# A change to a kernel

A Trainium2 kernel in raw Bass. Each change is traced through the code before it is run; then its result is given, and at the end why.

## The inputs

From the reference program:

~~~python
D_MODEL = 1024
BATCH = 1
SEQ = 256
DEPTH = 1
N_RET_HEADS = 8
RET_HEAD_DIM = D_MODEL // N_RET_HEADS
RET_WIDTH = N_RET_HEADS * RET_HEAD_DIM
RET_CHUNK = 128
ROPE_BASE = 10000.0
CONV_WIDTH = D_MODEL
CONV_GROUPS = 8
CONV_K = 3
FFN_HIDDEN = -(-8 * D_MODEL // (3 * 256)) * 256
EPS = 1e-6
N_MOD = 6
IN_SPLITS = [RET_WIDTH, RET_WIDTH, RET_WIDTH, RET_WIDTH,
             CONV_WIDTH, CONV_WIDTH, CONV_WIDTH,
             D_MODEL, D_MODEL]
IN_COLS = sum(IN_SPLITS)
DEPTH_2 = 2
CHUNK = 64
N_MIXERS = 2
N_RWKV = (DEPTH_2 + 1) // 2
N_MLSTM = DEPTH_2 // 2
NEG = -1e30
RW_HEAD = 64
RW_HEADS = D_MODEL // RW_HEAD
LORA_W = 64
LORA_A = 64
LORA_G = 160
RW_SEGS = (D_MODEL, LORA_W, D_MODEL, D_MODEL, LORA_A, LORA_G)
RW_IN = sum(RW_SEGS)
GN_EPS = 64e-5
ML_HEADS = 8
ML_QK = D_MODEL // 2 // ML_HEADS
ML_V = D_MODEL // ML_HEADS
ML_QKW = 2 * ML_HEADS * ML_QK
ML_VW = ML_HEADS * ML_V
ML_IN = ML_QKW + 2 * ML_VW + 2 * ML_HEADS
CONV_W = 4
GATE_CAP = 15.0
def setup_inputs(seed=0):
    out = dict(first_inputs(seed))
    for name, value in second_inputs(seed + 1).items():
        if name != "x":
            out[name + "_2"] = value
    return out
def setup_inputs(seed=0):
    import zlib
    import numpy as np
    out = dict(_drawn_inputs(seed))
    spreads = {}
    factors = {'ada_b': 3.178,
     'norm_mix_g': 8.0,
     'norm_ffn_g': 64.0,
     'final_norm_g': 2.8,
     'rw_w2_2': 8.0,
     'rw_a0_2': 8.0,
     'rw_k_k_2': 46.748,
     'rw_k_a_2': 23.237,
     'rw_gn_w_2': 31.853,
     'rw_gn_b_2': 64.0,
     'ml_conv_b_2': 8.0,
     'ml_b_i_2': 64.0,
     'ml_hn_w_2': 35.489,
     'ret_w_out': 4.312}
    for name, (base, spread) in spreads.items():
        noise = np.random.default_rng([zlib.crc32(name.encode()), seed]).standard_normal(out[name].shape)
        drawn = base * np.exp(spread * noise) if base else spread * noise
        out[name] = __import__('jax').numpy.asarray(drawn.astype(out[name].dtype))
    for name, factor in factors.items():
        out[name] = (out[name] * factor).astype(out[name].dtype)
    return out
~~~

## The kernel

This version passes the check below. Parts that the changes do not touch are left out, as marked.

~~~python
from contextlib import ExitStack
import concourse.bass as bass
import numpy as np
from concourse import mybir
F32 = mybir.dt.float32
F32R = mybir.dt.float32r
I32 = mybir.dt.int32
ALU = mybir.AluOpType
ACT = mybir.ActivationFunctionType
P = 128
D = 1024
T = 256
NF = D // P
PLANE = NF * T
FFN = 2816
NH = FFN // P
EPS = 1e-6
GN_EPS = 64e-5
KAPPA = float(np.exp(-0.5))
CH = 64
LEVELS = 5
CAP = 15.0
RING = 4
KT = 4
COLS = 512
SLOT = KT * COLS
NPLANES = 15
C_ID, C_ONE, C_BLK, C_MASK, C_LVL = 0, 128, 256, 384, 640
C_CAUS = C_LVL + 128 * (LEVELS + 1)
C_FREQ = C_CAUS + P
C_ZERO = C_FREQ + 2
NCONST = C_ZERO + 64
TWO_PI = (6.28125, 0.0019350051879882812, 3.019916050561733e-07)
VECS = [("c", 8), ("c_2", 8), ("ada_b", 48), ("ada_b_2", 96), ("norm_mix_g", 8), ("norm_ffn_g", 8),
# ... lines 35 to 37 left out
VOFF = {}
# ... lines 39 to 42 left out
NVEC = _n
# ... lines 44 to 69 left out
def build(nc, d):
    ctx = ExitStack()
    with ctx:
        def sb(name, shape, dt=F32):
            return ctx.enter_context(nc.sbuf_tensor(name, shape, dt))
        sems = {}
        def S(name):
            if name not in sems:
                sems[name] = ctx.enter_context(nc.semaphore(name))
            return sems[name]
# ... lines 80 to 82 left out
        X = sb("X", [P, NF, T])
        cst = sb("cst", [P, NCONST])
# ... lines 85 to 95 left out
        for first, n in ((0, 1), (1, 1), (2, 1), (3, 1), (4, 1), (5, 1), (2, 3), (5, 3)):
            with ExitStack() as at_plane:
                if first:
                    at_plane.enter_context(nc.sbuf_tensor(f"below{first}_{n}", [P, first, PLANE], F32))
                parts_r[first, n] = at_plane.enter_context(nc.sbuf_tensor(f"parts{first}_{n}", [P, n, PLANE], F32R))
        arena = sb("arena", [P, NPLANES, PLANE])
        acc = [ctx.enter_context(nc.psum_tensor(f"acc{b}", [P, 1024], F32)) for b in range(2)]
        aux = [ctx.enter_context(nc.psum_tensor(f"aux{b}", [P, 512], F32)) for b in range(4)]
        def pl(i):
            return arena[:, i, :].rearrange("p (f t) -> p f t", t=T)
        def plr(i):
            return parts_r[i, 1][:, 0, :].rearrange("p (f t) -> p f t", t=T)
        def bcast(ap, n):
            return ap.rearrange("p (a t) -> p a t", a=1).to_broadcast([ap.shape[0], n, ap.shape[1]])
        def cc(o, n=P):
            return cst[:, o:o + n]
        def V(name, i=0, n=1, rows=P):
            return vec[0:rows, VOFF[name] + i:VOFF[name] + i + n]
        ident, ones, blk = cc(C_ID), cc(C_ONE), cc(C_BLK)
        block = ctx.enter_context(nc.Block())
        acc_jobs, aux_jobs = {}, {}
        def wait_filled(e, kind, name):
            a, n = (acc_jobs, 2) if kind == "acc" else (aux_jobs, 4)
            a = a[name]
            e.wait_ge(S(f"{kind}_filled{a % n}"), a // n + 1)
            return (acc if kind == "acc" else aux)[a % n]
        def drained(kind, name):
            a, n = (acc_jobs, 2) if kind == "acc" else (aux_jobs, 4)
            return S(f"{kind}_drained{a[name] % n}")
        def wait_drained(e, kind, name):
            a, n = (acc_jobs, 2) if kind == "acc" else (aux_jobs, 4)
            a = a[name]
            e.wait_ge(S(f"{kind}_drained{a % n}"), a // n + 1)
# ... lines 129 to 134 left out
        def add_slot(kind, dst, srcs):
            slots.append((kind, dst, srcs))
            return len(slots) - 1
        def landed(e, j):
            n = sum(len(slots[i][2]) for i in range(j % RING, j + 1, RING))
            e.wait_ge(S(f"w_landed{j % RING}"), 16 * n)
        def rows_of(w, k0, n, c0, ncols):
            return (P, 0, n, ncols, w[k0 * P:(k0 + n) * P, c0:c0 + ncols].rearrange("(k p) n -> p k n", p=P))
        def ada_half():
            g, half = len(ada_slots) // 2, len(ada_slots) % 2
            if g < 36:
                w = (d["ada_w"][0], d["ada_w_2"][0], d["ada_w_2"][1])[g // 12]
                ada_slots.append(add_slot("ada", None, [rows_of(w, KT * half, KT, (g % 12) * COLS, COLS)]))
        def ahead(name, n):
            j, n_split = job_last[name], 0
            while j + 1 < min(len(slots), job_last[name] + RING) and n_split < n:
                j += 1
                n_split += slots[j][0] == "split"
            return j
        NO_ADA = ("ga", "gb", "co", "ro", "mo", "wl", "al", "w2", "a2", "gl", "g2", "gt")
        ADA_TWICE = ("fu00", "fu01", "fu10", "fu11")
        N_FIRST = 4
        def ada_sum(g):
            return arena[:, 10, COLS * g:COLS * (g + 1)] if g < N_FIRST else adaacc[:, :]
        A_IN, B_IN = (0, 1), (2, 3)
        HID_HI, HID_LO = 2, 5
        AR = arena[:, 4:6, :].rearrange("p a n -> p (a n)").rearrange("p (f g r t) -> p f g r t", f=NF, g=2, r=2)
        MM = arena[:, 11:15, :].rearrange("p a n -> p (a n)").rearrange("p (h q) -> p h q", q=512)
        TI = arena[:, 2, :].rearrange("p (h t) -> p h t", t=P)
        TT = arena[:, 3, :].rearrange("p (h t) -> p h t", t=P)
        NM = arena[:, 1, 0:1024].rearrange("p (b n) -> p b n", n=512)
        UU = arena[:, 1, 1024:2048].rearrange("p (b n) -> p b n", n=512)
        BTOK, KTOK = arena[:, 9, 0:1024], arena[:, 9, 1024:2048]
        XSA = arena[:, 2, 0:1024]
        SAT = arena[:, 2, 1024:2048]
# ... lines 170 to 176 left out
        gts = arena[0:NF, 8, 0:2048].rearrange("p (b t) -> p b t", t=T)
        dbuf = arena[:, 9, 0:1920].rearrange("p (b t) -> p b t", t=384)
        ebuf = arena[:, 10, 0:1024].rearrange("p (b t) -> p b t", t=T)
        silug = arena[:, 8, :].rearrange("p (b m t) -> p b m t", b=2, t=T)
        prod = arena[:, 9, :].rearrange("p (b m t) -> p b m t", b=2, t=T)
        def hid(base):
            return parts_r[base, 3][:, :, :].rearrange("p a n -> p (a n)")[:, 0:NH * T].rearrange(
                "p (f t) -> p f t", t=T)
        def tok(plane):
            return arena[:, plane, :].rearrange("p (g n) -> p g n", g=2)
        FW = [512] * 5 + [256]
        def level_steps(lv):
            steps = [("u", 0), ("u", 1), ("v", 0), ("u", 2), ("v", 1), ("t", 0), ("u", 3), ("v", 2), ("t", 1),
                     ("v", 3), ("t", 2), ("t", 3)]
            return [st for st in steps if lv < LEVELS or st[0] != "t"]
        @block.tensor
        def _(pe):
            FILLER = 7
            n_used, n_hi_used, n_in, n_h = [0], [0], [0], [0]
            def begin(kind, name):
                jobs, n = (acc_jobs, 2) if kind == "acc" else (aux_jobs, 4)
                a = jobs[name] = len(jobs)
                if a >= n:
                    pe.wait_ge(S(f"{kind}_drained{a % n}"), a // n)
                return (acc if kind == "acc" else aux)[a % n], S(f"{kind}_filled{a % n}"), a // n + 1
            def mm(out, lhsT, rhs, start, stop):
                return pe.matmul(out, lhsT, rhs, start=start, stop=stop, skip_group_check=True)
            def ada_reduce(g):
                ps, filled, _ = begin("aux", f"ada{g}")
                pe.wait_ge(S("ada_summed"), g + 1)
                for m in range(4):
                    last = mm(ps[:, m:m + 1], ada_sum(g)[:, m * P:(m + 1) * P], ones[:, 0:1], m == 0, True)
                last.then_inc(filled, 1)
            def new_input(n=NF):
                base = n_in[0]
                n_in[0] += n
                return lambda k: pe.wait_ge(S("in_ready"), base + k + 1)
            def parts_input():
                base = n_h[0]
                n_h[0] += NF
                return (lambda k: pe.wait_ge(S("h_hi"), base + k + 1)), new_input()
            streamed = []
            def stream(name, w, c0, ncols, nk, x_hi, x_lo, ready=None, tiles=None, srcs=None, reuse=None,
                       before_end=None, filler=0):
                tiles = tiles or [(m * P, P, m) for m in range(ncols // P)]
                todo = []
                if reuse is not None:
                    todo = [(0, nk, reuse)]
                else:
                    for k0 in range(0, nk, KT if ncols > 256 else 8):
                        n = min(KT if ncols > 256 else 8, nk - k0)
                        src = srcs if srcs else [rows_of(w, k0, n, c0, ncols)]
                        todo.append((k0, n, add_slot("split" if x_lo is not None else "raw", None, src)))
                        if name in ADA_TWICE and k0 == 0:
                            ada_half()
                ps, filled, nth = begin("acc", name)
                for i in range(filler):
                    mm(ps[:, 0:T], ones, cst[:, 0:T], True, True)
                after_job[name] = []
                def reduce_ready(before):
                    while 2 * len(streamed) + 1 < len(ada_slots) and ada_slots[2 * len(streamed) + 1] < before:
                        g = len(streamed)
                        streamed.append(g)
                        ada_reduce(g)
                        after_job[name].append(g)
                for k0, n, j in todo:
                    if x_lo is not None:
                        q = len(split_of)
                        split_of.append(j)
                        pe.wait_ge(S("w_hi"), q + 1)
                        w_h, w_l = whi[:, q % 2, :], wlo[:, q % 2, :]
                        if isinstance(ready, tuple):
                            parts = [(w_h, (x_hi,), ready[0]), (w_l, (x_hi,), None), (w_h, (x_lo,), ready[1])]
                        else:
                            parts = [(w_h, (x_hi, x_lo), ready), (w_l, (x_hi,), None)]
                    else:
                        landed(pe, j)
                        parts = [(ring[:, j % RING, :], (x_hi,), ready)]
                    for i, (wt, xs, wait) in enumerate(parts):
                        if i == 1:
                            if len(parts) == 2:
                                n_hi_used[0] += 1
                                last.then_inc(S("w_hi_used"), 1)
                                hi_used.append((S("w_hi_used"), n_hi_used[0]))
                            reduce_ready(j)
                            if before_end and k0 + n == nk:
                                before_end()
                            pe.wait_ge(S("w_split"), q + 1)
                        for i_m, (off, wd, m) in enumerate(tiles):
                            for k in range(n):
                                if wait and i_m == 0:
                                    wait(k0 + k)
                                rows = P if not srcs or k < len(srcs) - 1 else srcs[-1][0]
                                for x in xs:
                                    o = k * ncols + off
                                    last = mm(ps[0:wd, m * T:(m + 1) * T], wt[0:rows, o:o + wd],
                                              x[0:rows, k0 + k, :],
                                              k0 + k == 0 and i == 0 and x is xs[0] and m % 2 == 0,
                                              k0 + k == nk - 1 and i == len(parts) - 1)
                    if k0 + n < nk:
                        n_used[0] += 1
                        last.then_inc(S("w_used"), 1)
                        end = (S("w_used"), n_used[0])
                    else:
                        last.then_inc(filled, 1)
                        end = (filled, nth)
                    if x_lo is not None and len(parts) == 3:
                        hi_used.append(end)
                    if x_lo is not None:
                        used.append(end)
                    else:
                        freed[j] = end
                job_last[name] = max(j for _, _, j in todo)
                reduce_ready(job_last[name])
                if name[0:2] not in NO_ADA:
                    ada_half()
                return todo[-1][2]
            def norm(i, fs=range(NF)):
                if fs[0] == 0:
                    norm_ps[0] = begin("aux", f"norm{i}")[0:2]
                ps, filled = norm_ps[0]
                for f in fs:
                    pe.wait_ge(S("sq_ready"), NF * i + f + 1)
                    last = mm(ps[:, 0:T], ones, pl(14)[:, f, :], f == 0, f == NF - 1)
                if fs[-1] == NF - 1:
                    last.then_inc(filled, 1)
            norm_ps = [None]
            first_half, second_half = range(NF // 2), range(NF // 2, NF)
            def sums(name, sem, lhsT, plane, j):
                ps, filled, _ = begin("aux", f"{name}{j}")
                pe.wait_ge(S(sem), j + 1)
                mm(ps[:, :], lhsT, arena[:, plane, 512 * j:512 * (j + 1)], True, True).then_inc(filled, 1)
            def to_tokens(name, plane, g, b, waits):
                ps, filled, _ = begin("aux", f"{name}{g}{b}")
                waits()
                for m in range(4):
                    last = pe.matmul(ps[:, m * P:(m + 1) * P], pl(plane)[:, 4 * b + m, g * P:(g + 1) * P], ident,
                                     is_transpose=True, start=m == 0, stop=True, skip_group_check=True)
                last.then_inc(filled, 1)
            def ffn(l, wg, cg, wu, cu, wd, next_norm):
                x = (plr(0), plr(1))
                r = parts_input()
                for c, n in enumerate(FW):
                    stream(f"fg{l}{c}", wg, cg + COLS * c, n, NF, *x, ready=r if c == 0 else None,
                           filler=FILLER if c == 0 else 0)
                    stream(f"fu{l}{c}", wu, cu + COLS * c, n, NF, *x)
                r = new_input(NH)
                for c in range(2):
                    stream(f"fd{l}{c}", wd, COLS * c, COLS, NH, hid(HID_HI), hid(HID_LO), ready=r if c == 0 else None,
                           before_end=(lambda: norm(next_norm, first_half)) if c == 1 else None)
                norm(next_norm, second_half)
            def pair(name, w, c0, planes, ready=None, next_norm=None, filler=0):
                for c in range(2):
                    stream(f"{name}{c}", w, c0 + COLS * c, COLS, NF, plr(planes[0]), plr(planes[1]),
                           ready=ready if c == 0 else None, filler=filler if c == 0 else 0,
                           before_end=(lambda: norm(next_norm, first_half)) if next_norm and c == 1 else None)
                if next_norm:
                    norm(next_norm, second_half)
            for half in range(2 * N_FIRST):
                ada_half()
            pe.wait_ge(S("cst_in"), 16)
            for g in range(N_FIRST):
                if g == N_FIRST - 2:
                    norm(0)
                streamed.append(g)
                ada_reduce(g)
            w_in = d["w_in"][0]
            pair("q", w_in, 0, A_IN, parts_input())
            pe.wait_ge(S("cst_in"), 32)
            pair("k", w_in, D, A_IN)
            pair("v", w_in, 2 * D, A_IN)
            pair("g", w_in, 3 * D, A_IN)
            for g in range(2):
                for b in range(2):
                    to_tokens("vt", 4, g, b, lambda: wait_drained(pe, "acc", f"v{b}"))
            pair("b", w_in, 4 * D, A_IN)
            def ret_scores(h):
                ps, filled, _ = begin("aux", f"rs{h}")
                pe.wait_ge(S("roped"), 2)
                mm(ps[:, 0:T], pl(3)[:, h, 0:P], pl(2)[:, h, :], True, True)
                mm(ps[:, T:T + P], pl(3)[:, h, P:T], pl(2)[:, h, P:T], False, True).then_inc(filled, 1)
            def weighted(name, h, w, vplane, sem, n, den):
                ps, filled, _ = begin("aux", f"{name}{h}")
                pe.wait_ge(S(sem), n)
                last = mm(ps[:, 0:T], tok(vplane)[:, 0, h * P:(h + 1) * P], w[:, 0:T], True, False)
                last = mm(ps[:, P:T], tok(vplane)[:, 1, h * P:(h + 1) * P], w[:, T:T + P], False, True)
                if den:
                    last = mm(ps[:, T:2 * T], ones, w[:, 0:T], False, False)
                    last = mm(ps[:, T + P:2 * T], ones, w[:, T:T + P], False, True)
                last.then_inc(filled, 1)
            def ret_y(h):
                if h == 0:
                    for g in range(2):
                        for b in range(2):
                            wait_drained(pe, "aux", f"vt{g}{b}")
                weighted("ry", h, pbuf[:, h % 2, :], 5, "ret_w", h + 1, False)
            ret_scores(0)
            ret_scores(1)
            for n, (c0, nm) in enumerate([(5, "c"), (6, "u")]):
                for c in range(2):
                    stream(f"{nm}{c}", w_in, c0 * D + COLS * c, COLS, NF, plr(0), plr(1))
                    h = 2 * (2 * n + c)
                    ret_y(h)
                    ret_y(h + 1)
                    if h + 2 < NF:
                        ret_scores(h + 2)
                        ret_scores(h + 3)
            stream("ga0", w_in, 7 * D, COLS, NF, plr(0), plr(1))
            for h in range(NF):
                wait_drained(pe, "aux", f"ry{h}")
            for j in range(4):
                sums("rmean", "ry_all", ones, 13, j)
            stream("ga1", w_in, 7 * D + COLS, COLS, NF, plr(0), plr(1))
            for j in range(4):
                sums("rvar", "ret_sq", ones, 14, j)
            pair("gb", w_in, 8 * D, A_IN)
            pair("co", d["conv_w_out"][0], 0, B_IN, parts_input())
            pair("ro", d["ret_w_out"][0], 0, A_IN, parts_input())
            pair("mo", d["mix_w_out"][0], 0, B_IN, new_input(), 1)
            ffn(0, d["ffn_w_gate"][0], 0, d["ffn_w_up"][0], 0, d["ffn_w_down"][0], 2)
            norm(3)
            w_in = d["rw_w_in_2"][0]
            def small(name, w, c0, ncols, x, ready, tiles):
                stream(name, w, c0, ncols, NF, x, None, ready=ready, tiles=tiles)
            small("wl", w_in, D, 64, pl(0), new_input(), [(0, 64, 0)])
            small("al", w_in, 3 * D + 64, 64, pl(1), new_input(), [(0, 64, 0)])
            four = lambda c: [(c * COLS + m * P, P, m) for m in range(4)]
            for nm, src, w, x in (("w2", "wl", d["rw_w2_2"][0], lora[:, 0:1, :]),
                                  ("a2", "al", d["rw_a2_2"][0], lora[:, 1:2, :]),
                                  ("g2", "gl", d["rw_g2_2"][0], lora[:, 2:4, :])):
                if nm == "g2":
                    pair("r", w_in, 0, (0, 1), new_input())
                    pair("kk", w_in, D + 64, (4, 5), new_input())
                    small("gl", w_in, 3 * D + 128, 160, pl(14), new_input(), [(0, P, 0), (P, 32, 1)])
                    for j in range(4):
                        sums("kkn", "kk_sq", blk, 3, j)
                wait_drained(pe, "acc", src)
                if nm == "g2":
                    srcs = [(P, 0, 1, D, w[0:P, :].rearrange("(k p) n -> p k n", k=1)),
                            (32, D, 1, D, w[P:P + 32, :].rearrange("(k p) n -> p k n", k=1))]
                    nk = 2
                else:
                    srcs = [(64, 0, 1, D, w.rearrange("(k p) n -> p k n", k=1))]
                    nk = 1
                j = stream(nm + "0", w, 0, D, nk, x, None, tiles=four(0), srcs=srcs)
                stream(nm + "1", w, 0, D, nk, x, None, tiles=four(1), srcs=srcs, reuse=j)
            for j in range(4):
                sums("bon", "rk_ready", blk, 11, j)
            pair("vv", w_in, 2 * D + 64, (0, 1), new_input())
            for g in range(2):
                for b in range(2):
                    to_tokens("wt", 11, g, b, lambda: wait_drained(pe, "acc", f"vv{b}"))
            rows = [slice(0, 64), slice(64, 128)]
            bh, kh = pl(7), pl(10)
            for g in range(2):
                gs = slice(g * P, (g + 1) * P)
                for h in range(16):
                    f, i = h // 2, h % 2
                    ps, filled, _ = begin("aux", f"m{g}{h}")
                    if h == 0 and g == 0:
                        pe.wait_ge(S("hats"), 8)
                    mm(ps[:, 0:T], bh[rows[i], f, gs], AR[rows[i], f, g, :, :], True, True)
                    mm(ps[:, T:2 * T], kh[rows[i], f, gs], AR[rows[i], f, g, :, :], False, True).then_inc(filled, 1)
                for b in range(4):
                    ps, filled, _ = begin("aux", f"t{g}{b}")
                    pe.wait_ge(S("tt_ready"), (LEVELS + 1) * 4 * g + b + 1)
                    for m in range(4):
                        last = pe.matmul(ps[:, m * P:(m + 1) * P], TT[:, 4 * b + m, :], ident, is_transpose=True,
                                         start=m == 0, stop=True, skip_group_check=True)
                    last.then_inc(filled, 1)
                for nm, src in (("bt", 7), ("kt", 10)):
                    for b in range(2):
                        to_tokens(nm, src, g, b, lambda: None)
                for lv in range(1, LEVELS + 1):
                    for kind, b in level_steps(lv):
# ... lines 452 to 458 left out
                        for m in range(4):
                            o = ps[:, m * P:(m + 1) * P]
                            if kind == "u":
                                last = mm(o, NM[:, n % 2, m * P:(m + 1) * P], TI[:, 4 * b + m, :], m == 0, True)
                            elif kind == "v":
                                last = mm(o, UU[:, n % 2, m * P:(m + 1) * P], TT[:, 4 * b + m, :], m == 0, True)
                            else:
                                last = pe.matmul(o, TT[:, 4 * b + m, :], ident, is_transpose=True, start=m == 0,
                                                 stop=True, skip_group_check=True)
                        last.then_inc(filled, 1)
                yps, yfilled, _ = begin("acc", f"y{g}")
                for c in range(2):
# ... lines 471 to 473 left out
                    for f in range(NF):
                        mm(yps[:, f * P + 64 * c:f * P + 64 * c + 64], state[:, f, :], AR[:, f, g, 1, cs],
                           f % 4 == 0 and c == 0, False)
                    for b in range(2):
# ... lines 478 to 483 left out
                        for m in range(4):
                            f = 4 * b + m
                            mm(ps[cs, m * P:(m + 1) * P], AR[:, f, g, 0, cs], state[:, f, :], m == 0, False)
                            for i in range(2):
                                o = m * P + 64 * i
                                last = mm(ps[cs, o:o + 64], MM[:, 2 * f + i, T + 64 * c:T + 64 * c + 64],
                                          tok(0)[:, g, f * P + 64 * i:f * P + 64 * i + 64], False, True)
                        last.then_inc(filled, 1)
                    for b in range(2):
                        ps, filled, _ = begin("aux", f"sa{n}{b}")
                        wait_drained(pe, "aux", f"x{n}{b}")
                        for m in range(8):
                            h = 8 * b + m
                            last = mm(ps[cs, 64 * m:64 * m + 64], TT[cs, h, cs], XSA[cs, 64 * h:64 * h + 64],
                                      m == 0, True)
                        last.then_inc(filled, 1)
                    for b in range(2):
# ... lines 501 to 506 left out
                        for m in range(4):
                            f = 4 * b + m
                            fs = slice(f * P, (f + 1) * P)
                            mm(ps[:, m * P:(m + 1) * P], BTOK[cs, fs], SAT[cs, fs], m == 0, False)
                            last = mm(ps[:, m * P:(m + 1) * P], KTOK[cs, fs], tok(0)[cs, g, fs], False, True)
                        last.then_inc(filled, 1)
                for h in range(16):
                    f, i = h // 2, h % 2
                    o = yps[rows[i], f * P:(f + 1) * P]
                    mm(o, SAT[:, 64 * h:64 * h + 64], MM[:, h, P:2 * P], False, False)
                    last = mm(o, tok(0)[:, g, 64 * h:64 * h + 64], MM[:, h, 3 * P:4 * P], False, True)
                last.then_inc(yfilled, 1)
            wait_drained(pe, "acc", "y1")
# ... lines 520 to 541 left out
            def ml_num(h):
                if h == 0:
                    for g in range(2):
                        for b in range(2):
                            wait_drained(pe, "aux", f"mt{g}{b}")
                weighted("nd", h, dbuf[:, 3 + h % 2, :], 6, "ml_w", h + 1, True)
            for h in range(NF):
                ps, filled, _ = begin("aux", f"gb{h}")
                mm(ps[:, :], selm[:, h, :], gts[:, 4:6, :].rearrange("p a t -> p (a t)"), True, True)\
                    .then_inc(filled, 1)
                ps, filled, _ = begin("aux", f"ms{h}")
                pe.wait_ge(S("ml_act"), NF)
                rr = rows[h % 2]
                q, k = pl(3)[rr, h // 2, :], pl(3)[rr, 4 + h // 2, :]
                mm(ps[:, 0:T], k[:, 0:P], q, True, True)
                mm(ps[:, T:T + P], k[:, P:T], q[:, P:T], False, True).then_inc(filled, 1)
                if h >= 1:
                    ml_num(h - 1)
            ml_num(NF - 1)
            for j in range(4):
                sums("msq", "ml_sq", ones, 12, j)
            pair("lo", d["ml_w_out_2"][0], 0, A_IN, parts_input(), 6, 2 * FILLER)
            ffn(2, gu[1], 0, gu[1], FFN, d["ffn_w_down_2"][1], 7)
        @block.scalar
        def _(act):
            count = {}
            def do(ins, sig="act_step"):
                count[sig] = count.get(sig, 0) + 1
                last[0] = sig
                ins.then_inc(S(sig), 1)
            last = [None]
            def fence(sig=None):
                act.wait_ge(S(sig or last[0]), count[sig or last[0]])
            f_ = act.activation
            split_at = [0]
            def pump(upto):
                while split_at[0] < len(split_of) and split_of[split_at[0]] <= upto:
                    q = split_at[0]
                    j = split_of[q]
                    _, _, srcs = slots[j]
                    n = sum(s[2] * s[3] for s in srcs)
                    landed(act, j)
                    if q >= 2:
                        act.wait_ge(*hi_used[q - 2])
                        act.wait_ge(S("w_split"), q - 1)
                    f_(whi[:, q % 2, 0:n], ring[:, j % RING, 0:n], ACT.Copy).then_inc(S("w_hi"), 1)
                    split_at[0] += 1
            def job(name):
                pump(ahead(name, 2))
            def drain(kind, name, out, in_, func, last=True, **kw):
                ins = f_(out, in_, func, **kw)
                if last:
                    ins.then_inc(drained(kind, name), 1)
                else:
                    do(ins)
            def drain4(name, plane, c, func):
                job(name)
                ps = wait_filled(act, "acc", name)
                drain("acc", name, arena[:, plane, 1024 * c:1024 * (c + 1)], ps[:, :], func)
            def squares(i, fs):
                if fs[0] == NF // 2 or len(fs) == NF:
                    load_table(ACT.Sqrt)
                for f in fs:
                    if i:
                        act.wait_ge(S("x_ready"), NF * (i - 1) + f + 1)
                    do(f_(pl(14)[:, f, :], X[:, f, :], ACT.Square), "sq_ready")
            def last_pair(name, i):
                job(f"{name}0")
                squares(i, range(NF // 2))
                job(f"{name}1")
                squares(i, range(NF // 2, NF))
            def norm(i):
                ps = wait_filled(act, "aux", f"norm{i}")
                drain("aux", f"norm{i}", rs[:, :], ps[:, 0:T], ACT.Sqrt, scale=1.0 / D, bias=EPS)
            scaled = [0]
            def shift(l, which, val, planes, sig="h_hi"):
                for f in range(NF):
                    act.wait_ge(S("h_scaled"), NF * scaled[0] + f + 1)
                    out = plr(planes[0])[:, f, :] if planes else pl(val)[:, f, :]
                    do(f_(out, pl(val)[:, f, :], ACT.Identity,
                          bias=mods[:, l, 24 * which + f:24 * which + f + 1]), sig)
                scaled[0] += 1
            def highs(plane, val):
                for f in range(NF):
                    n_val[0] += 1
                    act.wait_ge(S("val_ready"), n_val[0])
                    do(f_(plr(plane)[:, f, :], pl(val)[:, f, :], ACT.Copy), "h_hi")
            n_val = [0]
            def load_table(func):
                do(f_(tiny[:, :], cst[:, C_ONE:C_ONE + 1], func))
            def head_inverse(name, plane, scale, eps):
                for j in range(4):
                    ps = wait_filled(act, "aux", f"{name}{j}")
                    drain("aux", f"{name}{j}", arena[:, plane, 512 * j:512 * (j + 1)], ps[:, :], ACT.Ln,
                          scale=scale, bias=eps)
                for j in range(4):
                    act.wait_ge(drained("aux", f"{name}{j}"), aux_jobs[f"{name}{j}"] // 4 + 1)
                    quarter = arena[:, plane, 512 * j:512 * (j + 1)]
                    do(f_(quarter, quarter, ACT.Exp, scale=-0.5), "head_inv")
            def ffn(l, i):
                for c, n in enumerate(FW):
                    job(f"fg{l}{c}")
                    ps = wait_filled(act, "acc", f"fg{l}{c}")
                    if c >= 2:
                        act.wait_ge(S("prod_ready"), len(FW) * l + c - 1)
                    drain("acc", f"fg{l}{c}", silug[:, c % 2, 0:n // P, :].rearrange("p m t -> p (m t)"),
                          ps[:, 0:2 * n], ACT.Silu)
                    job(f"fu{l}{c}")
                last_pair(f"fd{l}", i)
            act.dma_start(posi, d["positions"].partition_broadcast(P)).then_inc(S("pos_in"), 16)
            act.wait_ge(S("vec_in"), 16)
            do(f_(silu_c[:, :], vec[:, 0:16], ACT.Silu), "c_ready")
            act.wait_ge(S("cst_in"), 16)
            act.wait_ge(S("x_in"), 16)
            squares(0, range(NF))
            norm(0)
            pump(2 * N_FIRST + 1)
            shift(0, 0, 13, A_IN)
            act.wait_ge(S("angles"), 2)
            do(f_(sinb, sinb, ACT.Sin), "trig")
            do(f_(cosb, cosb, ACT.Sin), "trig")
            act.dma_start(arena[:, 11:13, :].rearrange("p a n -> p (a n)")[:, 0:NF * 384], d["dec"])\
                .then_inc(S("dec_in"), 16)
            for nm, plane, func in (("q", 2, ACT.Copy), ("k", 3, ACT.Copy), ("v", 4, ACT.Copy), ("g", 6, ACT.Silu),
                                    ("b", 7, ACT.Copy)):
                for c in range(2):
                    drain4(f"{nm}{c}", plane, c, func)
            def tokens(name, g, b, dst):
                ps = wait_filled(act, "aux", f"{name}{g}{b}")
                drain("aux", f"{name}{g}{b}", dst[:, 512 * b:512 * (b + 1)], ps[:, :], ACT.Copy)
            def ret_drain(h):
                ps = wait_filled(act, "aux", f"ry{h}")
                drain("aux", f"ry{h}", pl(13)[:, h, :], ps[:, 0:T], ACT.Copy)
            for n in range(4):
                if n < 2:
                    drain4(f"c{n}", 8, n, ACT.Copy)
                else:
                    job(f"u{n - 2}")
                ret_drain(2 * n)
                ret_drain(2 * n + 1)
            drain4("ga0", 9, 0, ACT.Sigmoid)
            for j in range(4):
                act.wait_ge(S("ret_c"), j + 1)
                do(f_(arena[:, 14, 512 * j:512 * (j + 1)], arena[:, 13, 512 * j:512 * (j + 1)], ACT.Square), "ret_sq")
            drain4("ga1", 9, 1, ACT.Sigmoid)
            load_table(ACT.Ln)
            head_inverse("rvar", 14, 1.0 / P, EPS)
            drain4("gb0", 10, 0, ACT.Sigmoid)
            job("gb1")
            highs(2, 7)
            drain4("gb1", 10, 1, ACT.Sigmoid)
            highs(0, 6)
            for nm in ("co", "ro"):
                for c in range(2):
                    job(f"{nm}{c}")
            last_pair("mo", 1)
            norm(1)
            shift(0, 1, 13, A_IN)
            ffn(0, 2)
            norm(2)
            squares(3, range(NF))
            norm(3)
            shift(1, 0, 2, None, "h_whole")
            for nm, rws, b, func in (("wl", 64, 0, ACT.Tanh), ("al", 64, 1, ACT.Copy)):
                job(nm)
                ps = wait_filled(act, "acc", nm)
                drain("acc", nm, lora[0:rws, b, :], ps[0:rws, 0:T], func)
            for nm, bias, plane in (("w2", "rw_w0_2", 6), ("a2", "rw_a0_2", 7)):
                for c in range(2):
                    job(f"{nm}{c}")
                    ps = wait_filled(act, "acc", f"{nm}{c}")
                    for m in range(4):
# ... lines 714 to 718 left out
            for j in range(4):
                act.wait_ge(S("kk_raw"), 2 * j + 2)
                do(f_(arena[:, 3, 512 * j:512 * (j + 1)], arena[:, 2, 512 * j:512 * (j + 1)], ACT.Square), "kk_sq")
            job("gl")
            ps = wait_filled(act, "acc", "gl")
            do(f_(lora[:, 2, :], ps[:, 0:T], ACT.Sigmoid))
# ... lines 725 to 747 left out
            def turn(name, g, b):
                ps = wait_filled(act, "aux", name)
                drain("aux", name, TI[:, 4 * b:4 * b + 4, :].rearrange("p h t -> p (h t)"), ps[:, :], ACT.Copy)
# ... lines 751 to 847 left out
        def _(dve):
            count = {}
            def do(ins, sig="dve_step"):
                count[sig] = count.get(sig, 0) + 1
                last[0] = sig
                ins.then_inc(S(sig), 1)
                return count[sig]
            last = [None]
            def fence(sig=None):
                dve.wait_ge(S(sig or last[0]), count[sig or last[0]])
# ... lines 858 to 861 left out
            def pump(upto):
                while at[0] <= min(upto, len(slots) - 1):
                    j = at[0]
                    kind, _, srcs = slots[j]
                    if kind == "split":
                        q = n_split[0]
                        n = sum(s[2] * s[3] for s in srcs)
                        dve.wait_ge(S("w_hi"), q + 1)
                        if q >= 2:
                            dve.wait_ge(*used[q - 2])
                        tt(wlo[:, q % 2, 0:n], ring[:, j % RING, 0:n], whi[:, q % 2, 0:n].bitcast(F32),
                           ALU.subtract).then_inc(S("w_split"), 1)
                        freed[j] = (S("w_split"), q + 1)
                        n_split[0] += 1
                    elif kind == "ada":
                        g, half = n_ada[0] // 2, n_ada[0] % 2
                        cs = silu_c[:, (0 if g < 12 else 8) + KT * half:][:, 0:KT]
                        if g == 0 and half == 0:
                            dve.wait_ge(S("c_ready"), 1)
                        landed(dve, j)
                        if half == 0 and g > N_FIRST:
                            wait_filled(dve, "aux", f"ada{g - 1}")
                        for k in range(KT):
                            w = ring[:, j % RING, k * COLS:(k + 1) * COLS]
                            if half == 0 and k == 0:
                                last_ada[0] = (S("dve_step"), do(ts(ada_sum(g), w, cs[:, 0:1], None, ALU.mult)))
                                continue
                            dve.wait_ge(*last_ada[0])
                            sig = "dve_step" if k < KT - 1 else ("ada_half", "ada_summed")[half]
                            n = do(stt(out=ada_sum(g), in0=w, scalar=cs[:, k:k + 1], in1=ada_sum(g),
                                       op0=ALU.mult, op1=ALU.add), sig)
                            last_ada[0] = (S(sig), n)
                        freed[j] = last_ada[0]
                        n_ada[0] += 1
                    at[0] += 1
            last_ada = [None]
            def ada_finish(g):
                ps = wait_filled(dve, "aux", f"ada{g}")
                l, c = g // 12, 4 * (g % 12)
                b = V("ada_b", c, 4) if l == 0 else V("ada_b_2", 48 * (l - 1) + c, 4)
                tt(mods[:, l, c:c + 4], ps[:, 0:4], b, ALU.add).then_inc(drained("aux", f"ada{g}"), 1)
                ada_done[0] = g
            ada_done = [-1]
            def job(name):
                pump(ahead(name, 1))
            def done(name):
                for g in after_job[name]:
                    ada_finish(g)
                pump(ahead(name, 2))
            def mod(l, i, f=0, n=1):
                g = 12 * l + (8 * i + f + n - 1) // 4
                assert g <= ada_done[0], (l, i, g, ada_done[0])
                return mods[:, l, 8 * i + f:8 * i + f + n]
            def mods_ready(l, i):
                g = 12 * l + (8 * i + 7) // 4
                assert g <= ada_done[0]
                wait_drained(dve, "aux", f"ada{g}")
            def plane_input(planes, plane, fs=range(NF)):
                hi, lo, val = plr(planes[0]), plr(planes[1]), pl(plane)
                n = do(cp(hi[:, fs[0], :], val[:, fs[0], :]))
                for f in fs:
                    m = n
                    if f != fs[-1]:
                        n = do(cp(hi[:, f + 1, :], val[:, f + 1, :]))
                    dve.wait_ge(S("dve_step"), m)
                    do(tt(lo[:, f, :], val[:, f, :], hi[:, f, :].bitcast(F32), ALU.subtract), "in_ready")
                fence()
            def lows(plane, val):
                for f in range(NF):
                    dve.wait_ge(S("h_hi"), n_highs[0] * NF + f + 1)
                    do(tt(plr(plane + 1)[:, f, :], pl(val)[:, f, :], plr(plane)[:, f, :].bitcast(F32), ALU.subtract),
                       "in_ready")
                n_highs[0] += 1
            def norm_scale(i):
                wait_drained(dve, "aux", f"norm{i}")
                do(dve.reciprocal(rs[:, :], rs[:, :]))
                fence()
# ... lines 939 to 961 left out
            def head_center(name, plane, n, sig):
                for j in range(4):
                    ps = wait_filled(dve, "aux", f"{name}mean{j}")
                    y = arena[:, plane, 512 * j:512 * (j + 1)]
                    stt(out=y, in0=ps[:, :], scalar=-1.0 / n, in1=y, op0=ALU.mult, op1=ALU.add)\
                        .then_inc(drained("aux", f"{name}mean{j}"), 1)
            n_head_inv = [0]
            def head_inv_ready():
                n_head_inv[0] += 1
                dve.wait_ge(S("head_inv"), n_head_inv[0])
            def update_x(name, l, i):
                for c in range(2):
                    job(f"{name}{c}")
                    ps = wait_filled(dve, "acc", f"{name}{c}")
                    for m in range(4):
# ... lines 977 to 985 left out
            def dve_drained(name):
                dve.wait_ge(S("x_ready"), count["x_ready"])
                dve.sem_inc(drained("acc", name), 1)
            def ffn(l, ml, mw):
                for c, n in enumerate(FW):
                    job(f"fg{l}{c}")
                    done(f"fg{l}{c}")
                    job(f"fu{l}{c}")
                    wait_drained(dve, "acc", f"fg{l}{c}")
                    ps = wait_filled(dve, "acc", f"fu{l}{c}")
                    pr = prod[:, c % 2, 0:n // P, :]
                    tt(pr.rearrange("p m t -> p (m t)"), ps[:, 0:2 * n],
                       silug[:, c % 2, 0:n // P, :].rearrange("p m t -> p (m t)"), ALU.mult)\
                        .then_inc(drained("acc", f"fu{l}{c}"), 1)
                    wait_drained(dve, "acc", f"fu{l}{c}")
                    o = slice(4 * c, 4 * c + n // P)
                    k = do(cp(hid(HID_HI)[:, o, :], pr), "prod_ready")
                    dve.wait_ge(S("prod_ready"), k)
                    for m in range(n // P):
                        do(tt(hid(HID_LO)[:, 4 * c + m, :], pr[:, m, :],
                              hid(HID_HI)[:, 4 * c + m, :].bitcast(F32), ALU.subtract), "in_ready")
                    done(f"fu{l}{c}")
                update_x(f"fd{l}", ml, mw)
            def skip(names):
                for n in names:
                    job(n)
                    done(n)
            pump(2 * N_FIRST - 3)
# ... lines 1014 to 1017 left out
            for g in range(N_FIRST - 2, N_FIRST):
                ada_finish(g)
            norm_mod(0, 0, 0, "norm_mix_g", 13, A_IN)
            pump(2 * N_FIRST + 1)
            dve.wait_ge(S("pos_in"), 16)
            dve.wait_ge(S("cst_in"), 32)
            scr = pl(9)
            do(cp(scr[:, 0, :], posi))
            fence()
            do(ts(scr[:, 0, :], scr[:, 0, :], cc(C_FREQ, 1), None, ALU.mult))
            fence()
            for dst, quarter in ((sinb, 0.0), (cosb, 0.25)):
                n = scr[:, 1, :]
                do(ts(n, scr[:, 0, :], float(1 / (2 * np.pi)), quarter, ALU.mult, ALU.add))
                fence()
                do(ts(n, n, 12582912.0, None, ALU.add))
                fence()
                do(ts(n, n, 12582912.0, None, ALU.subtract))
                fence()
                src = scr[:, 0, :]
                for part in TWO_PI:
                    do(stt(out=dst, in0=n, scalar=-part, in1=src, op0=ALU.mult, op1=ALU.add))
                    fence()
                    src = dst
                if quarter:
                    do(ts(dst, dst, float(np.pi / 2), None, ALU.add))
                    fence()
                do(ts(dst, dst, 3.1415925, -3.1415925, ALU.min, ALU.max), "angles")
            dve.wait_ge(S("trig"), 2)
            do(ts(sinb, sinb, cc(C_FREQ + 1, 1), None, ALU.mult))
            fence()
            def rope(plane, nm):
                for c in range(2):
                    wait_drained(dve, "acc", f"{nm}{c}")
                t, tmp = pl(plane), pl(14)
                for a, b in ((slice(0, 64), slice(64, 128)), (slice(64, 128), slice(0, 64))):
                    do(tt(tmp[a, :, :], t[b, :, :], bcast(sinb[b, :], NF), ALU.mult))
                fence()
                do(tt(t, t, bcast(cosb, NF), ALU.mult))
                fence()
                do(tt(t, t, tmp, ALU.add), "roped")
                fence("roped")
            skip(["q0", "q1", "k0"])
            rope(2, "q")
            skip(["k1", "v0"])
            rope(3, "k")
            skip(["v1", "g0", "g1"])
            for g in range(2):
                for b in range(2):
                    ps = wait_filled(dve, "aux", f"vt{g}{b}")
                    cp(tok(5)[:, g, 512 * b:512 * (b + 1)], ps[:, :]).then_inc(drained("aux", f"vt{g}{b}"), 1)
            skip(["b0", "b1"])
            def ret_weights(h):
                ps = wait_filled(dve, "aux", f"rs{h}")
                if h >= 2:
                    wait_filled(dve, "aux", f"ry{h - 2}")
                tt(pbuf[:, h % 2, :], ps[:, 0:384], dec[:, h, :], ALU.mult).then_inc(drained("aux", f"rs{h}"), 1)
                wait_drained(dve, "aux", f"rs{h}")
                dve.sem_inc(S("ret_w"), 1)
# ... lines 1077 to 1079 left out
            for n in range(4):
                nm = f"c{n}" if n < 2 else f"u{n - 2}"
                job(nm)
                if n >= 2:
                    c = n - 2
# ... lines 1085 to 1089 left out
                if n < 3:
                    ret_weights(2 * n + 2)
                    ret_weights(2 * n + 3)
            job("ga0")
            done("ga0")
            for h in range(NF):
# ... lines 1096 to 1098 left out
            for j in range(4):
                wait_drained(dve, "aux", f"rmean{j}")
                dve.sem_inc(S("ret_c"), 1)
            job("ga1")
            done("ga1")
            for c in range(2):
# ... lines 1105 to 1107 left out
            for f in range(NF):
# ... lines 1109 to 1115 left out
                if f == 1:
                    job("gb0")
                if f == 3:
                    done("gb0")
                if f == 5:
                    job("gb1")
            lows(2, 7)
            done("gb1")
# ... lines 1124 to 1132 left out
            for c in range(2):
                job(f"co{c}")
                wait_drained(dve, "acc", f"gb{c}")
                ps = wait_filled(dve, "acc", f"co{c}")
# ... lines 1137 to 1139 left out
            for c in range(2):
                job(f"ro{c}")
                ps = wait_filled(dve, "acc", f"ro{c}")
                o = arena[:, 9, 1024 * c:1024 * (c + 1)]
# ... lines 1144 to 1163 left out
            def mixed(i, plane, sig="in_ready"):
                for f in range(NF):
                    do(stt(out=pl(plane)[:, f, :], in0=xx[:, f, :], scalar=V("rw_mix_2", 8 * i + f), in1=hf[:, f, :],
                           op0=ALU.mult, op1=ALU.add), sig)
# ... lines 1168 to 1344 left out
            G = lambda i: gts[:, i, :]
# ... lines 1346 to 1421 left out
        def _(sp):
            sp.dma_start(vec[:, :], d["vec"]).then_inc(S("vec_in"), 16)
            for j, (kind, _, srcs) in enumerate(slots):
                if j == 1:
                    sp.dma_start(cst[:, 0:C_BLK], d["cst"][:, 0:C_BLK]).then_inc(S("cst_in"), 16)
                if j == 2 * N_FIRST - 4:
                    sp.dma_start(X[:, :, :], d["x"]).then_inc(S("x_in"), 16)
                if j == 2 * N_FIRST + 3:
                    sp.dma_start(cst[:, C_BLK:], d["cst"][:, C_BLK:]).then_inc(S("cst_in"), 16)
                if j >= RING:
                    sp.wait_ge(*freed[j - RING])
# ... lines 1433 to 1439 left out
_VEC_NAMES = [n for n, _ in VECS]
_BIG = ["positions", "ada_w", "w_in", "ret_w_out", "conv_w_out", "mix_w_out", "ffn_w_gate", "ffn_w_up", "ffn_w_down",
        "ada_w_2", "rw_w_in_2", "rw_w2_2", "rw_a2_2", "rw_g2_2", "rw_w_out_2", "ml_w_in_2", "ml_b_i_2", "ml_b_f_2",
        "ml_w_out_2", "ffn_w_gu_2", "ffn_w_down_2"]
def kernel(**inputs):
# ... lines 1445 to 1453 left out
    for n, a in arrays.items():
        d[n] = nc.dram_tensor(f"in_{n}", a.shape, mybir.dt.from_np(a.dtype), kind="ExternalInput").ap()
    d["out"] = nc.dram_tensor("out_y", (P, NF, T), F32, kind="ExternalOutput").ap()
# ... lines 1457 to 1461 left out
~~~

## The check

Each version is built for the chip and then run in the instruction-level simulator with its race detector on. The run must end, and the outputs must be finite and agree with the reference within bounds. A version can fail by a data race, a semaphore race, a deadlock, NaN or inf, wrong values, a read of memory that it has not written, or a refusal by the build. The simulator fills memory that was never written with NaN and refuses most reads of bytes that still belong to an earlier tile.

## Change 1, to the kernel above

~~~diff
--- before.py
+++ after.py
@@ -201,6 +201,9 @@
                 return (acc if kind == "acc" else aux)[a % n], S(f"{kind}_filled{a % n}"), a // n + 1
             def mm(out, lhsT, rhs, start, stop):
                 return pe.matmul(out, lhsT, rhs, start=start, stop=stop, skip_group_check=True)
+            def keep_busy(ps, n):
+                for i in range(n):
+                    mm(ps[:, 0:T], ones, cst[:, 0:T], True, True)
             def ada_reduce(g):
                 ps, filled, _ = begin("aux", f"ada{g}")
                 pe.wait_ge(S("ada_summed"), g + 1)
@@ -230,8 +233,7 @@
                         if name in ADA_TWICE and k0 == 0:
                             ada_half()
                 ps, filled, nth = begin("acc", name)
-                for i in range(filler):
-                    mm(ps[:, 0:T], ones, cst[:, 0:T], True, True)
+                keep_busy(ps, filler)
                 after_job[name] = []
                 def reduce_ready(before):
                     while 2 * len(streamed) + 1 < len(ada_slots) and ada_slots[2 * len(streamed) + 1] < before:
@@ -291,10 +293,11 @@
                 if name[0:2] not in NO_ADA:
                     ada_half()
                 return todo[-1][2]
-            def norm(i, fs=range(NF)):
+            def norm(i, fs=range(NF), filler=0):
                 if fs[0] == 0:
                     norm_ps[0] = begin("aux", f"norm{i}")[0:2]
                 ps, filled = norm_ps[0]
+                keep_busy(ps, filler)
                 for f in fs:
                     pe.wait_ge(S("sq_ready"), NF * i + f + 1)
                     last = mm(ps[:, 0:T], ones, pl(14)[:, f, :], f == 0, f == NF - 1)
@@ -394,18 +397,18 @@
             pair("ro", d["ret_w_out"][0], 0, A_IN, parts_input())
             pair("mo", d["mix_w_out"][0], 0, B_IN, new_input(), 1)
             ffn(0, d["ffn_w_gate"][0], 0, d["ffn_w_up"][0], 0, d["ffn_w_down"][0], 2)
-            norm(3)
+            norm(3, filler=FILLER)
             w_in = d["rw_w_in_2"][0]
-            def small(name, w, c0, ncols, x, ready, tiles):
-                stream(name, w, c0, ncols, NF, x, None, ready=ready, tiles=tiles)
-            small("wl", w_in, D, 64, pl(0), new_input(), [(0, 64, 0)])
+            def small(name, w, c0, ncols, x, ready, tiles, filler=0):
+                stream(name, w, c0, ncols, NF, x, None, ready=ready, tiles=tiles, filler=filler)
+            small("wl", w_in, D, 64, pl(0), new_input(), [(0, 64, 0)], 3 * FILLER)
             small("al", w_in, 3 * D + 64, 64, pl(1), new_input(), [(0, 64, 0)])
             four = lambda c: [(c * COLS + m * P, P, m) for m in range(4)]
             for nm, src, w, x in (("w2", "wl", d["rw_w2_2"][0], lora[:, 0:1, :]),
                                   ("a2", "al", d["rw_a2_2"][0], lora[:, 1:2, :]),
                                   ("g2", "gl", d["rw_g2_2"][0], lora[:, 2:4, :])):
                 if nm == "g2":
-                    pair("r", w_in, 0, (0, 1), new_input())
+                    pair("r", w_in, 0, (0, 1), new_input(), filler=FILLER)
                     pair("kk", w_in, D + 64, (4, 5), new_input())
                     small("gl", w_in, 3 * D + 128, 160, pl(14), new_input(), [(0, P, 0), (P, 32, 1)])
                     for j in range(4):
@@ -1042,6 +1045,8 @@
                 if quarter:
                     do(ts(dst, dst, float(np.pi / 2), None, ALU.add))
                     fence()
+                else:
+                    job("q0")
                 do(ts(dst, dst, 3.1415925, -3.1415925, ALU.min, ALU.max), "angles")
             dve.wait_ge(S("trig"), 2)
             do(ts(sinb, sinb, cc(C_FREQ + 1, 1), None, ALU.mult))
~~~

### Trace

1. The hunks in order.
 - `keep_busy(ps, n)` is a new helper in the tensor block: n matmuls into `ps[:, 0:T]`, reading `ones` and `cst[:, 0:T]`, each with start and stop true. No semaphore.
 - `stream` calls `keep_busy(ps, filler)` in place of the same inline loop.
 - `norm` gains `filler=0` and calls the helper on its aux bank after `begin`, before the first `sq_ready` wait.
 - `norm(3, filler=FILLER)` puts 7 matmuls into one aux bank. `small` gains a filler; "wl" gets 21 into an acc tensor. `pair("r", ...)` gets 7 at r0.
 - In the vector block, the angle loop gains `else: job("q0")`, ahead of the clamp that increments `angles`. It touches the ring, `whi`, `wlo`, `adaacc` or plane 10, and waits on `w_hi`, `w_landed` and `used`.

2. Helper and `stream`. Is `ones` bound when the helper runs, and is T the same extent? `ident, ones, blk = cc(C_ID), cc(C_ONE), cc(C_BLK)` stands at build level before the block, and T is 256. The issued matmuls are the same as before for "mo", "fg" and "lo". `cst[:, 0:T]` is columns 0 to 255, which the first constant DMA (`cst[:, 0:C_BLK]`) fills; the PE waited `cst_in` 16 before its first `ada_reduce`. No change here.

3. `norm(3, filler=FILLER)`. Could the filler pollute the sum or hit a bank still being read? `begin("aux", ...)` issues `pe.wait_ge(S(f"{kind}_drained{a % n}"), a // n)` before returning the bank, so the previous reader is done. The norm's first matmul has start equal to `f == 0`, which is true, on the same 256 columns and 128 partitions. The Trainium skill's PSUM page says that such a matmul clears the bits of the bank over the quadrants written and overwrites the data, so the seven products vanish. PE matmuls complete in issue order by the tensor engine page. `filled` is incremented only on the last norm matmul, so no reader enters early. Other `norm` calls pass filler 0; with `fs=second_half` the helper issues nothing and cannot clobber a half sum.

4. `small("wl", ..., 3 * FILLER)`. The filler writes 128 partitions of columns 0 to 255; the job writes `ps[0:64, 0:T]`. The first real matmul has `k0 + k == 0 and i == 0 and ... m % 2 == 0`, so start is true and quadrants 0 and 1 are cleared and overwritten. Rows 64 to 127 keep filler values and set bits. Does anything read or add to them? The ACT drain takes `ps[0:rws, 0:T]` with rws 64. The next job on that acc tensor, "w20", uses full-height tiles with start at m = 0 and m = 2, which clears all four quadrants of each bank first. That closes the leftovers.

5. `pair("r", ..., filler=FILLER)`. `filler if c == 0 else 0` gives r0 seven matmuls. r0 starts with m = 0 start true on all rows of bank 0, and m = 1 then finds its bits clear. `new_input()` is still called in the same order, so the `in_ready` bases do not move.

6. `job("q0")` in the vector block. `for dst, quarter in ((sinb, 0.0), (cosb, 0.25))`: 0.0 is false, so the else branch runs in the first trip, for `sinb`. At that moment `angles` has been incremented zero times. The job is `pump(ahead(name, 1))`, so its bound needs numbers.
 The PE block first runs `for half in range(2 * N_FIRST): ada_half()`, giving ada slots 0 to 7. "q0" has nk 8 and KT 4: split slots 8 and 9, so `job_last["q0"]` is 9. "q0" is not in `NO_ADA`, so `ada_half` adds slot 10. "q1" adds split slots 11 and 12, then ada slot 13. This agrees with `pump(2 * N_FIRST + 1)`, bound 9, meaning both q0 slots.
 `ahead("q0", 1)`: j starts at 9, bound min(len, 13). j = 10 is ada, n_split 0; j = 11 is split, n_split 1; the loop stops. It returns 11.

7. The vector engine had run `pump(2 * N_FIRST + 1)`, so `at[0]` is 10 and two splits (q = 0, 1) are done. Slot 10: kind ada, g = 4, half 0. `if half == 0 and g > N_FIRST` is 4 > 4, false. `landed` is met when SP's DMA for slot 10 arrives; SP waits on `freed[6]`, an early ada slot. This slot passes. Slot 11: q = 2, and `dve.wait_ge(S("w_hi"), q + 1)` demands `w_hi` >= 3.

8. Who raises `w_hi` to 3? In the printed code only the ACT pump does: `f_(whi[...]...).then_inc(S("w_hi"), 1)`. ACT's order at this point is `norm(0)`, `pump(2 * N_FIRST + 1)`, `shift(0, 0, 13, A_IN)`, `act.wait_ge(S("angles"), 2)`, the two Sin activations, the `dec` DMA, then `drain4("q0", ...)`, whose `job` pumps further. In `pump(9)` the loop condition is `split_of[split_at[0]] <= upto`. `split_of` is 8, 9, 11, ...; 8 and 9 qualify, 11 does not. So `w_hi` stands at 2 when ACT reaches the `angles` wait.

9. Can ACT pass `angles` >= 2 first? The increments come from `do(ts(dst, dst, 3.1415925, -3.1415925, ...), "angles")` in the vector block. The first follows `job("q0")` in program order, and the second is a trip later. The vector queue cannot go past its own wait on `w_hi` >= 3. ACT waits for `angles`, which stays 0; the vector engine waits for `w_hi`, which stays 2. The cycle has two members and needs no timing.
 Before the change the vector engine first pumped slot 11 at `skip(["q0", ...])`, after `dve.wait_ge(S("trig"), 2)`, so ACT was already past the `angles` wait.

10. Could an unseen line break the cycle? Lines left out of the ACT block come after `drain4("q0")` in its program, so they are behind the same wait. The omitted lines before the block functions hold lists and helpers that are already used consistently with bound 9. PE is no help: q0 uses `w_hi` 1 and 2, then q1 waits at `pe.wait_ge(S("w_hi"), q + 1)` for 3. SP then stalls behind `freed`, with nothing else feeding ACT.

11. Weighing. The filler matmuls are all overwritten by a start matmul and do no harm. The vector call is certain on every schedule: the vector engine waits for the third high part, ACT makes it only after both angles, and both angles lie behind that wait. The forecast is that the run stops near the rotary angles, before the q projection is drained, with ACT, the vector engine and then PE stuck.

Verdict before the run: it deadlocks (chance of passing: 3 in 100).

### Result

The version deadlocked.

~~~text
DeadlockException: Deadlock detected!
simulate(): machine quiescent with 44 timeline(s) still parked — deadlock:
  core 0 I-11558: parked on SemWait { wait: SyncWait { sync_type: semaphore, id: 148, ant_name: Some("angles"), wait_mode: sem_ge_imm, wait_value: Some(2), wait_reg: None }, receive_overhead_ns: 8 }
  core 0 I-13108: parked on SemWait { wait: SyncWait { sync_type: semaphore, id: 168, ant_name: Some("mm_ready"), wait_mode: sem_ge_imm, wait_value: Some(4), wait_reg: None }, receive_overhead_ns: 35 }
  core 0 I-13349: parked on SemWait { wait: SyncWait { sync_type: semaphore, id: 109, ant_name: Some("w_hi"), wait_mode: sem_ge_imm, wait_value: Some(3), wait_reg: None }, receive_overhead_ns: 11 }
  core 0 I-16124: parked on SemWait { wait: SyncWait { sync_type: semaphore, id: 111, ant_name: Some("w_split"), wait_mode: sem_ge_imm, wait_value: Some(3), wait_reg: None }, receive_overhead_ns: 0 }
  core 0 I-207: parked on SemWait { wait: SyncWait { sync_type: semaphore, id: 109, ant_name: Some("w_hi"), wait_mode: sem_ge_imm, wait_value: Some(3), wait_reg: None }, receive_overhead_ns: 29 }
[cut]
~~~

## Trying a fix

Steps 6 to 9 found it: `angles` parked at 2 is ACT's wait, and `w_hi` parked at 3 fits the vector engine and PE. The message is cut. ACT must supply the third high part before its `angles` wait, which keeps the early `job("q0")`; trimming that job would not.

~~~diff
--- before.py
+++ after.py
@@ -661,4 +661,5 @@
             pump(2 * N_FIRST + 1)
             shift(0, 0, 13, A_IN)
+            pump(ahead("q0", 1))
             act.wait_ge(S("angles"), 2)
             do(f_(sinb, sinb, ACT.Sin), "trig")
~~~

ACT now pumps to slot 11 after `shift`, so `w_hi` reaches 3 without `angles`. Besides the landing of slot 11, its new waits need `w_used` 1 and `w_split` 1. PE's first q0 chunk supplies the former from the shifted highs, the lows and the first split, all ahead of the angle loop. The vector wait on `used[0]` is the same count. Existing guards still order buffer reuse. The remaining risk is a fault in the fillers that the deadlock hid; their start matmuls make it small. Chance of passing: 94 in 100.

The patched version passed the check.

The run confirms that ACT reaches the third high part before `angles`, and that the fillers left in place do no harm; the patched version was not run on a chip. The patch cures the fault and keeps `job("q0")` and all of the change. It is not the patch that ties Sin to q0's first chunk: the early `job("q0")` already makes the vector engine wait on `used[0]`, which is `w_used` 1, before it raises `angles`. The forecast's "the lows" ahead of the angle loop rests on the left-out body of `norm_mod`.

## Why change 1 failed

The rule comes from the code: two in-order streams must not each wait for a count that the other raises only after its own wait. Before the change the vector engine first pumped slot 11 after `dve.wait_ge(S("trig"), 2)`, so ACT was already past `angles`. A chip would hang as well, on an unsatisfiable set of semaphore waits as the Trainium skill's page on debugging hangs describes; it was not run there.

The trace in hindsight. The forecast was right. Steps 8 and 9 decided it, and the counts of steps 6 and 7 hold on a recount. The run agrees with step 10 on SP: slot 15 waits on `freed[11]`, which is `w_split` 3. Step 10 leaned on left-out lines where it says they "hold lists and helpers"; the result bears out its conclusion. The filler steps 2 to 5 also stand: the patched version keeps those matmuls and passes.

To carry over. When a call that consumes another engine's output is moved earlier on an in-order queue, compute the highest count it waits for and check that the producer reaches it before any wait of its own for a count that this queue raises only after the moved call.
